# A change to a kernel

A Trainium2 kernel in Tile. Each change is traced through the code before it is run; then its result is given, and at the end why.

## The inputs

From the reference program:

~~~python
D_MODEL = 1024
BATCH = 1
SEQ = 1024
DEPTH = 2
CTX_LEN = 256
GRID_W = 64
D_MIX = D_MODEL
EPS = 1e-6
A_HEADS = 4
A_DK = 128
A_DV = 128
A_QK_WIDTH = A_HEADS * A_DK
A_WIDTH = A_HEADS * A_DV
A_CONV = 5
A_CHUNK = 64
B_HEADS = 4
B_NOPE = 64
B_ROPE = 32
B_V = 64
B_Q_LORA = 192
B_KV_LORA = 128
B_WIDTH = B_HEADS * B_V
B_QBLOCK = 128
ROPE_THETA = 10000.0
C_WIDTH = D_MIX - A_WIDTH - B_WIDTH
C_CONV = 3
IN_SIZES = (A_QK_WIDTH, A_QK_WIDTH, A_WIDTH, A_WIDTH, 2 * A_HEADS, 2 * A_HEADS,
            B_Q_LORA, B_KV_LORA + B_ROPE, B_WIDTH,
            C_WIDTH, C_WIDTH, C_WIDTH, C_WIDTH)
N_IN = sum(IN_SIZES)
kernel_name = "hybrid_parallel_heads_dit_block"
F32 = jnp.float32
_drawn_inputs = setup_inputs
def setup_inputs(seed: int = 0) -> dict:
    key = jax.random.key(seed)
    ks = jax.random.split(key, 20)
    nrm = lambda k, shape, s: jax.random.normal(k, shape, F32) * s
    x = nrm(ks[0], (BATCH, SEQ, D_MODEL), 1.0)
    c = nrm(ks[1], (BATCH, D_MODEL), 1.0)
    ctx = nrm(ks[2], (BATCH, CTX_LEN, D_MODEL), 1.0)
    c_ctx = nrm(ks[3], (D_MODEL,), 1.0)
    w_ada = nrm(ks[4], (DEPTH, D_MODEL, 3 * D_MODEL), 0.5 * D_MODEL ** -0.5)
    b_ada = nrm(ks[5], (DEPTH, 3 * D_MODEL), 0.02)
    norm_g = 1.0 + nrm(ks[6], (DEPTH, D_MODEL), 0.1)
    w_in = nrm(ks[7], (DEPTH, D_MODEL, N_IN), D_MODEL ** -0.5)
    gdn_conv = nrm(ks[8], (DEPTH, A_CONV, 2 * A_QK_WIDTH + A_WIDTH), A_CONV ** -0.5)
    gdn_a_log = jnp.log(jax.random.uniform(ks[9], (DEPTH, 2, A_HEADS), F32, 1.0, 16.0))
    dt = jnp.exp(jax.random.uniform(ks[10], (DEPTH, 2, A_HEADS), F32, math.log(1e-3), math.log(1e-1)))
    gdn_dt_bias = dt + jnp.log(-jnp.expm1(-dt))
    gdn_norm_g = 1.0 + nrm(ks[11], (DEPTH, A_DV), 0.1)
    mla_q_norm_g = 1.0 + nrm(ks[12], (DEPTH, B_Q_LORA), 0.1)
    mla_w_qb = nrm(ks[13], (DEPTH, B_Q_LORA, B_HEADS * (B_NOPE + B_ROPE)), B_Q_LORA ** -0.5)
    mla_kv_norm_g = 1.0 + nrm(ks[14], (DEPTH, B_KV_LORA), 0.1)
    mla_w_kvb = nrm(ks[15], (DEPTH, B_KV_LORA, B_HEADS * (B_NOPE + B_V)), B_KV_LORA ** -0.5)
    conv_w = nrm(ks[16], (DEPTH, C_CONV, C_WIDTH), C_CONV ** -0.5)
    w_out = nrm(ks[17], (DEPTH, D_MIX, D_MODEL), D_MIX ** -0.5)
    final_norm_g = 1.0 + nrm(ks[18], (D_MODEL,), 0.1)
    return {"x": x, "c": c, "ctx": ctx, "c_ctx": c_ctx, "w_ada": w_ada, "b_ada": b_ada,
            "norm_g": norm_g, "w_in": w_in, "gdn_conv": gdn_conv, "gdn_a_log": gdn_a_log,
            "gdn_dt_bias": gdn_dt_bias, "gdn_norm_g": gdn_norm_g, "mla_q_norm_g": mla_q_norm_g,
            "mla_w_qb": mla_w_qb, "mla_kv_norm_g": mla_kv_norm_g, "mla_w_kvb": mla_w_kvb,
            "conv_w": conv_w, "w_out": w_out, "final_norm_g": final_norm_g}
def setup_inputs(seed=0):
    import zlib
    import numpy as np
    out = dict(_drawn_inputs(seed))
    spreads = {}
    factors = {'ctx': 4.294,
     'c_ctx': 5.896,
     'gdn_norm_g': 2.864,
     'mla_q_norm_g': 8.0,
     'mla_w_qb': 4.418,
     'mla_kv_norm_g': 8.0}
    for name, (base, spread) in spreads.items():
        noise = np.random.default_rng([zlib.crc32(name.encode()), seed]).standard_normal(out[name].shape)
        drawn = base * np.exp(spread * noise) if base else spread * noise
        out[name] = __import__('jax').numpy.asarray(drawn.astype(out[name].dtype))
    for name, factor in factors.items():
        out[name] = (out[name] * factor).astype(out[name].dtype)
    return out
~~~

## The kernel

This version passes the check below. Parts that the changes do not touch are left out, as marked.

~~~python
from contextlib import ExitStack
import concourse.bass as bass
import concourse.tile as tile
from concourse import mybir
from concourse._compat import with_exitstack
F32 = mybir.dt.float32
F32R = mybir.dt.float32r
ACTF = mybir.ActivationFunctionType
ALU = mybir.AluOpType
AX = mybir.AxisListType
D = 1024
KD = 8
NT = 10
NX = 8
TOK = 1280
# ... lines 16 to 22 stand in the diff
@with_exitstack
def kernel_body(
    ctx: ExitStack,
    tc: tile.TileContext,
    x: bass.AP,
    ctx_in: bass.AP,
    cvec: bass.AP,
    w_ada: bass.AP,
    b_ada: bass.AP,
    vecs: bass.AP,
    w_blk: bass.AP,
    w_ab: bass.AP,
    gdn_a_log: bass.AP,
    gdn_dt_bias: bass.AP,
    mla_w_qb: bass.AP,
    mla_w_kvb: bass.AP,
# ... lines 39 to 44 stand in the diff
    DEPTH = w_ada.shape[0]
    sb = ctx.enter_context(tc.tile_pool(name="sb", bufs=1))
    ps = ctx.enter_context(tc.tile_pool(name="ps", bufs=1, space=bass.MemoryType.PSUM))
    dr = ctx.enter_context(tc.tile_pool(name="dr", bufs=1, space=bass.MemoryType.DRAM))
    BUFS = {"B16": 7, "B4": 2, "W8": 2, "T5": 5, "P4": 4, "P2": 7, "sm": 4, "h5": 2, "br": 1, "st": 8}
    def st(shape, tag, dtype=F32, name=None):
        return sb.tile(shape, dtype, tag=tag, name=name or tag, bufs=BUFS[tag])
    def const(shape, name, dtype=F32):
        return sb.tile(shape, dtype, tag=name, name=name, bufs=1)
    def bank():
        return ps.tile([128, 512], F32, tag="b", name="bank", bufs=8)
    def dram(shape, name):
        return dr.tile(shape, F32, tag=name, name=name, bufs=1)
    V, A, P, T, S = nc.vector, nc.scalar, nc.gpsimd, nc.tensor, nc.sync
    def bc(ap, n):
        return ap.unsqueeze(2).to_broadcast([ap.shape[0], ap.shape[1], n])
    def split(raw, hi, lo, eng=V):
        A.activation(out=hi, in_=raw, func=ACTF.Copy)
        eng.tensor_tensor(out=lo, in0=raw, in1=hi.bitcast(F32), op=ALU.subtract)
    def copy_a(out, in_):
        A.activation(out=out, in_=in_, func=ACTF.Copy)
    def mm3(outp, pairs):
        n = len(pairs)
        for q, (lh, rh) in enumerate(pairs):
            T.matmul(outp, lhsT=lh, rhs=rh, start=q == 0, stop=q == n - 1)
    class Sched:
# ... lines 71 to 73 left out
        def add(self, *gens):
            for g in gens:
                self.lanes.append([self.now, g])
# ... lines 77 to 82 left out
        def tick(self, dt):
            self.now += dt
            for lane in list(self.lanes):
                if lane[0] <= self.now:
                    d = next(lane[1], self)
                    if d is self:
                        self.lanes.remove(lane)
                    else:
                        lane[0] = self.now + (3.0 if d is None else d)
        def until(self, cond):
            n = 0
            while not cond():
                self.tick(1.0)
                n += 1
                assert n < 3000
    sch = Sched()
    class Flags(dict):
        def put(self, key, delay=0.0):
            self[key] = sch.now + delay
        def ok(self, *keys):
            return all(k in self and self[k] <= sch.now for k in keys)
    ccol = st([128, 2, KD], "sm", name="ccol")
    S.dma_start(out=ccol, in_=cvec)
    cst = const([128, C_END], "cst")
    ident = cst[:, C_ID:C_ID + 128]
    cos = cst[:, C_COS:C_COS + 128].rearrange("p (t f) -> p t f", t=8)
    sin = cst[:, C_SIN:C_SIN + 128].rearrange("p (t f) -> p t f", t=8)
    half = const([128, NT], "half")
    P.memset(half, 0.5)
    nhalf = const([128, 4], "nhalf")
    P.memset(nhalf, -0.5)
# ... lines 114 to 120 stand in the diff
    mm_d = dram([NT, 128, 4, 128], "mm_d")
    e_d = dram([NT, 128, 4, 128], "e_d")
    nn_d = dram([NT, 128, 2, 4, 128], "nn_d")
    qk_d = dram([NT, 128, 2, 4, 128], "qk_d")
    o_d = dram([NT, 128, 4, 128], "o_d")
    xs_d = dram([NT, 128, D], "xs_d")
    row_d = dram([3, 80, 128], "row_d")
    mb_d = dram([NT, 4, 128, 32], "mb_d")
    blk_o = dram([3, 2, 4, 4, 128, 32], "blk_o")
    csl = const([128, KD, 32], "csl")
    gt = {nm: const([128, NT, 8], nm) for nm in ("beta", "gc", "negeg", "bco", "bd", "gtot")}
# ... lines 132 to 139 left out
    P.memset(csl, 0.0)
    LY = [dict(A2=const([128, 2, KD], f"A2{l}"), B2=const([128, 2, KD], f"B2{l}"), col=const([128, 102], f"col{l}"),
               gate=dram([2, D], f"gate_d{l}")) for l in range(DEPTH)]
    def vectors(l):
        S.dma_start(out=LY[l]["col"], in_=vecs[l])
    csum = cst[:, C_SUM:C_SUM + 32]
    class Ada:
# ... lines 147 to 156 left out
        def bias(self, q):
# ... lines 158 to 161 left out
        def close(self, third, q, pm, brow=None):
# ... lines 163 to 171 left out
            p3 = pc[:, 0:4].rearrange("p (b t) -> p b t", b=2)
# ... lines 173 to 211 left out
        S.dma_start(out=xt, in_=x_src(l, i))
# ... lines 213 to 216 left out
        A.activation(out=jk, in_=xt, func=ACTF.Square, accum_out=s2)
# ... lines 218 to 222 left out
    def h_tile(l, i, xn, h):
# ... lines 224 to 226 left out
        for q in range(2):
            pt = bank()
# ... lines 229 to 231 left out
            for k in range(4):
                kk = 4 * q + k
                A.activation(out=hm[:, k], in_=pt[:, k * 128:(k + 1) * 128], func=ACTF.Identity,
                             scale=y["A2"][:, t, kk:kk + 1], bias=y["B2"][:, t, kk:kk + 1])
            hi, lo = (w[:, 4 * q:4 * q + 4, off:off + 128] for w in h)
# ... lines 237 to 239 left out
    A.activation(out=csl[:, :, 0:2].rearrange("p k t -> p t k"), in_=ccol, func=ACTF.Silu)
# ... lines 241 to 246 left out
    S.dma_start(out=cst[:, 0:C_UP], in_=cst_in[:, 0:C_UP])
# ... lines 248 to 254 left out
    def load_w(l, c0):
        wr = st([128, KD, 128], "P4", name="wr")
        S.dma_start(out=wr, in_=w_blk[l, (c0 - (O_ZB - O_AB if c0 >= O_ZB else 0)) // 128])
# ... lines 258 to 262 left out
    for l in range(DEPTH):
        last = l == DEPTH - 1
        n_act = NX if last else NT
        col = LY[l]["col"]
        wm, wmf = [], Flags()
        def load_mla(ahead=2):
            wm.extend(st([128, KD, N_AB], "B16", F32R, name=f"wm_{w}") for w in ("hi", "lo"))
            def get(k2):
                wr = st([128, 2, N_AB], "P4", name="wr")
# ... lines 272 to 274 left out
            for k2 in range(4):
                yield 2.0
                kk = slice(2 * k2, 2 * k2 + 2)
# ... lines 278 to 281 left out
        def rope(dst, i, nh):
            x0, x1 = dst[..., 0::2], dst[..., 1::2]
            t = st([128, 4, 4, 16], "sm", name="rt")
            cb = cos[:, i:i + 1, :].to_broadcast([128, nh, 16])
            sb_ = sin[:, i:i + 1, :].to_broadcast([128, nh, 16])
            P.tensor_tensor(t[:, 0, 0:nh], x0, cb, ALU.mult)
            P.tensor_tensor(t[:, 1, 0:nh], x1, sb_, ALU.mult)
            P.tensor_tensor(t[:, 2, 0:nh], x0, sb_, ALU.mult)
            P.tensor_tensor(t[:, 3, 0:nh], x1, cb, ALU.mult)
            P.tensor_tensor(x0, t[:, 0, 0:nh], t[:, 1, 0:nh], ALU.subtract)
            P.tensor_tensor(x1, t[:, 2, 0:nh], t[:, 3, 0:nh], ALU.add)
# ... lines 293 to 312 left out
        def to_rows(src, slot):
            pr = bank()
# ... lines 315 to 364 left out
        class Block:
# ... lines 366 to 370 left out
            def split(self):
                self.w = split_w(self.wr)
            def mm(self, g):
                t0, n = GROUPS[g]
                pb = bank()
# ... lines 376 to 383 left out
        def conv(pad, taps, hi):
            acc = st([128, PADW], "T5", name="acc")
# ... lines 386 to 397 left out
        def conv_block(nm, h):
            n_tok = 1024 if (last and nm == "q") else TOK
            hi = 1026 if n_tok == 1024 else 1286
            base = {"q": 0, "k": 4, "v": 8}[nm] + h
            hold = {}
            def post0(b):
# ... lines 404 to 411 left out
                acc = conv(pad, [t * 12 + base for t in range(5)], hi)
# ... lines 413 to 418 left out
            def src(i):
# ... lines 420 to 423 left out
            def post1(b):
# ... lines 425 to 429 left out
                for g, t0, n, _ in parts(n_tok):
                    pt = bank()
                    i0, m = t0 // 128, n // 128
                    for i in range(m):
                        T.transpose(pt[:, i * 128:(i + 1) * 128], src(i0 + i), ident)
                    p3 = pt[:, 0:n].rearrange("p (i d) -> p i d", i=m)
# ... lines 436 to 448 left out
                if nm == "k" and h == 3:
                    r2 = st([128, 4, NT], "h5", name="r2")
# ... lines 451 to 470 left out
        def z_block(base, j, dst):
            hold = {}
            def post_g(b, g):
                t0, n = GROUPS[g]
# ... lines 475 to 486 left out
        def c_block(j, part):
            hi = 1026 if last else 1286
            def post0(b):
                pr = parts(n_tok_a)
# ... lines 491 to 504 left out
                else:
                    acc = keep["a"]
# ... lines 507 to 538 left out
        def prep_q(i):
# ... lines 540 to 548 left out
            pq = bank()
# ... lines 550 to 555 left out
        def base_inverse(bt, tiles):
            while not prepped.ok("rows", *tiles):
                yield 1.0
            i0 = min(tiles[0], NT - 4) if len(tiles) == 4 else 2
# ... lines 560 to 575 left out
            for k in range(31, 0, -1):
                w = 32 - k
                pr = st([128, 256], "sm", name="pr")
# ... lines 579 to 587 left out
        def merge(i, bt, tl):
# ... lines 589 to 634 left out
            for q, (d, a, e) in enumerate(prs):
                fn = copy_a if q % 2 else (lambda o, n: V.tensor_copy(out=o, in_=n))
# ... lines 637 to 647 left out
            for h in range(4):
                for d in range(2):
                    a, e = 64 * d, 64 * (1 - d)
                    T.matmul(n23[a:a + 64, h, :], lhsT=Z2[e:e + 64, h, :], rhs=N[e:e + 64, d, h, e:e + 64],
                             start=True, stop=True, tile_position=(e, a))
            for d in range(2):
                a, e = 64 * d, 64 * (1 - d)
                copy_a(N[a:a + 64, d, :, e:e + 64], n23[a:a + 64])
# ... lines 656 to 659 left out
        def run_blocks(blocks, hooks):
            n = len(blocks)
            for q in range(n):
# ... lines 663 to 665 left out
                for n_g, (g, _, w, _) in enumerate(parts(b.n_tok)):
# ... lines 667 to 669 left out
                if q + 2 < n:
                    blocks[q + 2].split()
                if q + 3 < n:
                    blocks[q + 3].load()
                if q == n - 2:
                    load_qkv()
                b.post0(b)
# ... lines 677 to 698 stand in the diff
                yield 1.0
# ... lines 700 to 705 stand in the diff
            yield 3.0
            pt = bank()
            T.transpose(pt[:, 0:128], mk[:, 0:128], ident)
            T.transpose(pt[0:32, 128:256], mk[:, 128:160], ident)
            cs = slice(i * 128, (i + 1) * 128)
            copy_a(ckv[0][:, cs], pt[:, 0:128])
            copy_a(pes[64:96, cs], pt[0:32, 128:256])
# ... lines 713 to 747 stand in the diff
        bl += [conv_block("v", h) for h in range(4)]
        bl += [z_block(O_ZA, j, za_d) for j in range(2, 4)] + [z_block(O_ZB, j, zb_d) for j in range(2)]
        todo = [8, 9] * last + [i for i in range(NT) if i < NX or not last]
        def mla_next():
            i = todo.pop(0)
            mla_tile(i)
            sch.tick(3.7)
        def fill(cond):
            while not cond():
                if todo and wmf.ok(0) and hdone.ok(todo[0]):
                    mla_next()
                else:
                    sch.tick(1.0)
                    assert sch.now < 1e4, (l, todo, hdone, wmf)
        free = Flags()
        def adas():
            yield from Ada(l, (2,)).lane()
            if not last:
# ... lines 766 to 822 left out
        S.dma_start(out=dtb[:, 0], in_=gdn_dt_bias[l].rearrange("a b -> (a b)").partition_broadcast(128))
        S.dma_start(out=dtb[:, 1], in_=gdn_a_log[l].rearrange("a b -> (a b)").partition_broadcast(128))
# ... lines 825 to 851 left out
        def start_prep():
            sch.pool([prep(i) for bt in batches for i in bt], 1)
        def start_base():
# ... lines 855 to 857 left out
            sch.add(bases())
        def start_merge():
            todo_m = list(merges)
            def worker(first):
                while todo_m:
                    if first or (len(based) == 3 and free.ok("ada", "q")):
                        yield from todo_m.pop(0)
                    else:
                        yield 1.0
            sch.add(worker(True), worker(False))
        def start_kv():
            sch.pool([kv_lane(i) for i in range(NT)], 3)
        sch.add(gates_())
        if last:
            sch.add(adas())
        run_blocks(bl, {4: start_prep, 5: start_base, 9: start_prep_q, 8: start_merge, 21: start_kv})
        sch.until(lambda: len(kvf) == NT)
        wk, ckv, pes = qkv["wk"], qkv["c"], qkv["pe"]
# ... lines 876 to 882 stand in the diff
            wv = wk[:, :, 256:512]
            mm3(pv[:, 0:256], ((ckv[0][:, cs], wv[:, 0]), (ckv[1][:, cs], wv[:, 0]), (ckv[0][:, cs], wv[:, 1])))
            copy_a(vx[:, i], pv[:, 0:256])
        def k_pair(h0):
            ws = wk[:, :, 64 * h0:64 * h0 + 128]
            for g in (2, 0, 1):
                t0, n = GROUPS[g]
                cs = slice(t0, t0 + n)
                pk = bank()
                mm3(pk[:, 0:n], ((ws[:, 0], ckv[0][:, cs]), (ws[:, 0], ckv[1][:, cs]), (ws[:, 1], ckv[0][:, cs])))
                for r in range(2):
                    h = h0 + r
                    hi, lo = (kh[:, h, cs], kl[:, h, cs]) if g < 2 else (kc[:, 0, h, :], kc[:, 1, h, :])
# ... lines 896 to 970 stand in the diff
        def rslot():
            rpos["n"] = (rpos["n"] + 1) % 14
            return ring[rpos["n"] // 8][:, rpos["n"] % 8]
        seen = {}
        recurred = Flags()
        def recur(d):
            Sd = ring[1][:, 6 + d]
            def load(i):
                ld = {}
                for nm, src in (("vr", vr_d[i]), ("n", nn_d[i, :, d]), ("kt", kt_d[i])):
                    ld[nm] = rslot()
                    S.dma_start(out=ld[nm], in_=src)
                if i < n_act:
                    ld["qk"] = rslot()
                    S.dma_start(out=ld["qk"], in_=qk_d[i, :, d])
                    if i != order[d][0]:
                        ld["qd"] = rslot()
                        S.dma_start(out=ld["qd"], in_=row_d[1, i * 8 + g0:i * 8 + g0 + 4, :].partition_broadcast(128))
                return ld
            g0 = 4 * d
            nxt = None
            for s, i in enumerate(order[d]):
                if nxt is None:
                    while not merged.ok(i):
                        yield 1.0
                    nxt = load(i)
                    yield 3.0
                ld = nxt
                nxt = None
                need_o = i < n_act
                qd = ld.get("qd")
                X = ld["vr"]
                if s:
                    p3 = bank().rearrange("p (h f) -> p h f", h=4)
# ... lines 1005 to 1024 left out
                for h in range(4):
                    T.matmul(d3[:, h], lhsT=ld["kt"][:, h], rhs=vd[:, h], start=True, stop=True)
                if need_o:
                    o3 = bank().rearrange("p (h f) -> p h f", h=4)
                    for h in range(4):
                        if s:
                            T.matmul(o3[:, h], lhsT=qd[:, h], rhs=Sd[:, h], start=True, stop=False)
                        T.matmul(o3[:, h], lhsT=ld["qk"][:, h], rhs=vv[:, h], start=not s, stop=True)
                if s:
                    for h in range(4):
                        V.scalar_tensor_tensor(out=Sd[:, h], in0=Sd[:, h], scalar=gtot[:, i, g0 + h:g0 + h + 1], in1=d3[:, h],
                                               op0=ALU.mult, op1=ALU.add)
                else:
                    V.tensor_copy(out=Sd, in_=d3)
                if need_o:
                    ot = st([128, 4, 128], "P2", name="ot")
                    if i in seen:
                        S.dma_start(out=ot, in_=o_d[i])
                        V.tensor_tensor(out=ot, in0=o3, in1=ot, op=ALU.add)
                    else:
                        copy_a(ot, o3)
                    S.dma_start(out=o_d[i], in_=ot)
                    seen[i] = True
                if s + 1 < NT and merged.ok(order[d][s + 1]):
                    nxt = load(order[d][s + 1])
# ... lines 1050 to 1063 stand in the diff
        wof = Flags()
        def load_wo():
            while not recurred.ok(0, 1):
                yield 1.0
            for nm, src in (("gate_x", LY[l]["gate"][0]), ("gate_c", final_norm_g if last else LY[l]["gate"][1])):
                gates.append(st([128, D], "B4", name=nm))
                S.dma_start(out=gates[-1], in_=src.partition_broadcast(128))
            for q in range(2):
                wh = st([128, KD, 512], "B16", F32R, name="wo_hi")
                wl = st([128, KD, 512], "B16", F32R, name="wo_lo")
                yield from load_wo_half(q, wh, wl)
# ... lines 1075 to 1094 stand in the diff
            so = st([128, 4], "st", name="so")
            jk = st([128, 128], "h5", name="jk4")
            for h in range(4):
                A.activation(out=jk, in_=ot[:, h], func=ACTF.Square, accum_out=so[:, h:h + 1])
            V.scalar_tensor_tensor(out=so, in0=so, scalar=1.0 / 128, in1=s_2[:, :, i], op0=ALU.mult, op1=ALU.mult)
            P.tensor_scalar(so, so, 1.0, EPS, ALU.mult, ALU.add)
            P.tensor_tensor(so, so, nhalf[:, 0:4], ALU.pow)
# ... lines 1102 to 1104 left out
            pt = bank()
            for h in range(4):
                T.transpose(pt[:, h * 128:(h + 1) * 128], ot[:, h], ident)
            V.scalar_tensor_tensor(out=raw[:, 0:4, :], in0=pt.rearrange("p (h f) -> p h f", h=4), scalar=col[:, 74:75], in1=za,
                                   op0=ALU.mult, op1=ALU.mult)
            mix = st([128, 2, KD, 128], "W8", F32R, name="mix")
            split(raw[:, 0:4], mix[:, 0, 0:4], mix[:, 1, 0:4])
            split(raw[:, 4:8], mix[:, 0, 4:8], mix[:, 1, 4:8], P)
# ... lines 1113 to 1115 left out
            for q in range(2):
                pw = bank()
                wh, wl = wo[q]
                mm3(pw, [(mix[:, a_, k], w_[:, k]) for a_, w_ in ((0, wh), (1, wh), (0, wl)) for k in range(KD)])
                cs = slice(512 * q, 512 * q + 512)
# ... lines 1121 to 1123 left out
                if last:
                    if q == 0:
                        sf = st([128, 2], "st", name="sf")
                    A.activation(out=tm, in_=xt[:, cs], func=ACTF.Square, scale=D ** -0.5, accum_out=sf[:, q:q + 1])
            if not last:
                S.dma_start(out=xs_d[i], in_=xt)
                return
            V.scalar_tensor_tensor(out=sf[:, 0:1], in0=sf[:, 0:1], scalar=EPS, in1=sf[:, 1:2], op0=ALU.add, op1=ALU.add)
            P.tensor_tensor(sf[:, 0:1], sf[:, 0:1], nhalf[:, 0:1], ALU.pow)
            for q in range(2):
                cs = slice(512 * q, 512 * q + 512)
                V.scalar_tensor_tensor(out=xt[:, cs], in0=xt[:, cs], scalar=sf[:, 0:1], in1=gates[1][:, cs], op0=ALU.mult, op1=ALU.mult)
                S.dma_start(out=out[0, i * 128:(i + 1) * 128, cs], in_=xt[:, cs])
        done, hdone, zpre = {}, Flags(), []
        fg = [finish(i) for i in act]
        hg.clear()
        def ahead(q):
            for lag in (2, 1, 0):
                if 0 <= q - lag < n_act:
                    next(fg[q - lag], None)
        def h_lane(i, nl):
            xn = x_norm(done[i], done[i] if i in act[6:9] else None)
            yield 2.0
            while grp(i) == 1 and not wof.ok(1):
                yield 1.0
            if grp(i) not in hg:
                hg[grp(i)] = alloc_h(grp(i))
# ... lines 1151 to 1178 stand in the diff
            if q < n_act + 2:
                sch.tick(10.4)
            if last:
                continue
            if q > n_act:
                zpre.append(split_w(zr))
            if n_act <= q < n_act + 2:
                zr = load_w(l + 1, O_ZA + 128 * (q - n_act))
            if q == n_act + 2:
                wof.put(1)
            sch.add(h_lane(act[q - 3], l + 1))
_OUTS = [((1, 1024, 1024), 'float32')]
def _constants():
    import numpy as np
    a = np.zeros((128, C_END), np.float32)
    a[:, C_ID:C_ID + 128] = np.eye(128)
    a[:, C_UP:C_UP + 128] = np.triu(np.ones((128, 128)))
    a[:, C_LO:C_LO + 128] = np.tril(np.ones((128, 128)))
    a[:, C_ONE:C_ONE + 128] = 1.0
    r = np.repeat(np.arange(16), 64).astype(np.float32)
    w = np.tile(np.arange(64), 16).astype(np.float32)
    inv = np.power(np.float32(10000.0), -np.arange(8, dtype=np.float32) / np.float32(8)).astype(np.float32)
    ang = np.concatenate([r[:, None] * inv, w[:, None] * inv], axis=-1).astype(np.float32)
# ... lines 1202 to 1213 stand in the diff
    depth = inputs["w_in"].shape[0]
    rows = np.zeros((depth, 102, 128), np.float32)
    rows[:, 0:60] = inputs["gdn_conv"].reshape(depth, 60, 128)
    rows[:, 60:68] = inputs["norm_g"].reshape(depth, 8, 128)
# ... lines 1218 to 1224 stand in the diff
    blocks = np.concatenate([w[..., 0:O_AB], w[..., O_ZB:]], axis=-1)
    given = {
        "x": inputs["x"],
        "ctx": inputs["ctx"],
        "cvec": np.stack([inputs["c"][0], inputs["c_ctx"]]).reshape(2, KD, 128).transpose(2, 0, 1),
        "w_ada": inputs["w_ada"],
        "b_ada": inputs["b_ada"],
        "vecs": rows.transpose(0, 2, 1),
        "w_blk": blocks.reshape(depth, 128, KD, -1, 128).transpose(0, 3, 1, 2, 4),
        "w_ab": w[..., O_AB:O_ZB],
# ... lines 1235 to 1241 stand in the diff
    import concourse.bacc as _bacc
    import concourse.tile as _tile
    from concourse import mybir as _mybir
    from concourse.bass_utils import run_bass_kernel_spmd as _run
    nc = _bacc.Bacc("TRN2", target_bir_lowering=False, num_devices=1)
    arrays, args = {}, []
    for name, a in _layout(inputs).items():
        arrays[f"in_{name}_dram"] = a
        args.append(nc.dram_tensor(f"in_{name}_dram", a.shape, _mybir.dt.from_np(a.dtype), kind="ExternalInput").ap())
    for i, (shape, dtype) in enumerate(_OUTS):
        dt = _mybir.dt.from_np(_np.dtype(dtype))
        args.append(nc.dram_tensor(f"out_{i}_dram", shape, dt, kind="ExternalOutput").ap())
# ... lines 1254 to 1258 left out
~~~

## The check

Each version is built for the chip and then run in the instruction-level simulator with its race detector on. The run must end, and the outputs must be finite and agree with the reference within bounds. A version can fail by a data race, a semaphore race, a deadlock, NaN or inf, wrong values, a read of memory that it has not written, or a refusal by the build. The simulator fills memory that was never written with NaN and refuses most reads of bytes that still belong to an earlier tile. Tile gives a tile its slot at its first write; tiles of one tag take their slots in the order in which the code first writes them, while other ready work may be reordered; a deadlock over slots is found when the kernel is built. The race detector takes semaphore waits and drains, with what follows from them, as order. Queue order serves between TensorE's matmuls and transposes, except in the row-tile case below; on another engine it does not order a compute instruction's write after an earlier compute instruction's read, whatever the distance. It also counts as data races, when nothing orders them, two engines on one PSUM bank and 32-partition quadrant, reads included; two matmuls from different row tiles of one tiling mode into one bank and quadrant; and two Pool instructions in which different Q7 cores both read or both write the same 16 partitions, the cores being counted from each operand's start partition. A wait on an engine's compute instruction covers its earlier compute instructions. Most reads of SBUF or PSUM bytes last written under another tensor's name are refused, padding included.

## Change 1, to the kernel above

~~~diff
--- before.py
+++ after.py
@@ -16,7 +16,7 @@
 EPS = 1e-6
 O_Q, O_K, O_V, O_ZA, O_AB, O_ZB, O_H, O_BG, O_CG, O_ZC = 0, 512, 1024, 1536, 2048, 2416, 2672, 2928, 3184, 3440
 N_AB = 368
-C_ID, C_SUM, C_UP, C_LO, C_ONE, C_COS, C_SIN, C_SEL, C_END = 0, 128, 160, 288, 416, 544, 672, 800, 1056
+C_ID, C_SUM, C_UP, C_LO, C_ONE, C_COS, C_SIN, C_END = 0, 128, 160, 288, 416, 544, 672, 800
 GROUPS = ((0, 512), (512, 512), (1024, 256))
 SEGS = ((0, 2, 1024), (1024, 1030, 256))
 PADW = 1288
@@ -39,6 +39,7 @@
     w_out: bass.AP,
     final_norm_g: bass.AP,
     cst_in: bass.AP,
+    rot_in: bass.AP,
     out: bass.AP,
 ):
     nc = tc.nc
@@ -114,7 +115,7 @@
     za_d = dram([4, 128, TOK], "za_d")
     zb_d = dram([2, 128, TOK], "zb_d")
     cx_d = dram([2, 128, TOK], "cx_d")
-    bx_d = dram([128, NT, 2, 128], "bx_d")
+    bx_d = dram([2, 128, TOK], "bx_d")
     mla_d = dram([NT, 128, 352], "mla_d")
     kt_d = dram([NT, 128, 4, 128], "kt_d")
     vr_d = dram([NT, 128, 4, 128], "vr_d")
@@ -677,22 +678,29 @@
         qkv = {}
         sc = 96.0 ** -0.5
         def load_qkv():
-            wq_r = st([128, 2, 384], "P4", name="wq_r")
-            S.dma_start(out=wq_r[:, 0], in_=mla_w_qb[l, 0:128, :])
-            S.dma_start(out=wq_r[0:64, 1], in_=mla_w_qb[l, 128:192, :])
+            wq_r = st([128, 2, 4, 128], "P4", name="wq_r")
+            hq = mla_w_qb[l].rearrange("p (h f) -> p h f", h=4)
+            S.dma_start(out=wq_r[:, 0, :, 0:96], in_=hq[0:128])
+            for r in range(2):
+                S.dma_start(out=wq_r[64 * r:64 * r + 64, 1, :, 0:96], in_=hq[128:192])
             wk_r = st([128, 512], "P2", name="wk_r")
             for w in range(2):
                 S.dma_start(out=wk_r[:, 256 * w:256 * w + 256].rearrange("p (h f) -> p h f", h=4),
                             in_=mla_w_kvb[l].rearrange("p (h s f) -> s p h f", h=4, s=2)[w])
-            wq = st([128, 2, 2, 384], "W8", F32R, name="wq")
-            for b_, m in ((0, 128), (1, 64)):
-                V.tensor_scalar(wq_r[0:m, b_], wq_r[0:m, b_], col[0:m, 75 + b_:76 + b_], sc, ALU.mult, ALU.mult)
-                split(wq_r[0:m, b_], wq[0:m, 0, b_], wq[0:m, 1, b_])
+            wq = st([128, 4, 4, 128], "W8", F32R, name="wq")
+            for b_ in range(2):
+                V.tensor_scalar(wq_r[:, b_, :, 0:96], wq_r[:, b_, :, 0:96], col[:, 75 + b_:76 + b_], sc, ALU.mult, ALU.mult)
+                P.tensor_scalar(wq_r[:, b_, :, 96:128:2], wq_r[:, b_, :, 65:96:2], -1.0, None, ALU.mult)
+                P.tensor_copy(out=wq_r[:, b_, :, 97:128:2], in_=wq_r[:, b_, :, 64:96:2])
+            split(wq_r[:, 0], wq[:, 0], wq[:, 1])
+            copy_a(wq[:, 2], wq_r[:, 1])
+            V.tensor_tensor(out=wq[0:64, 3], in0=wq_r[0:64, 1], in1=wq[0:64, 2].bitcast(F32), op=ALU.subtract)
+            P.memset(wq[64:128, 3].bitcast(F32), 0.0)
             wk = st([128, 2, 512], "P4", F32R, name="wk")
             V.tensor_scalar(wk_r, wk_r, col[:, 77:78], None, ALU.mult)
             split(wk_r, wk[:, 0], wk[:, 1])
             qkv.update(wq=wq, wk=wk)
-            sch.add(q_tile(act[0]))
+            sch.add(q_rows(qgs[0]))
         kvf = Flags()
         def kv_lane(i):
             while len(merged) < NT:
@@ -700,6 +708,7 @@
             if "c" not in qkv:
                 qkv["c"] = [st([128, TOK], "T5", F32R, name=f"ckv{w}") for w in range(2)]
                 qkv["pe"] = st([128, TOK], "T5", name="pes")
+                P.memset(qkv["pe"][96:97], 1.0)
             ckv, pes = qkv["c"], qkv["pe"]
             mk = st([128, 160], "P2", name="mk")
             S.dma_start(out=mk, in_=mla_d[i, :, 192:352])
@@ -713,35 +722,52 @@
             V.tensor_tensor(out=ckv[1][:, cs], in0=pt[:, 0:128], in1=ckv[0][:, cs].bitcast(F32), op=ALU.subtract)
             kvf.put(i)
         act = [i for i in (8, 9, 0, 1, 2, 3, 4, 5, 6, 7) if i < n_act]
-        Q = {}
-        def q_tile(i):
-            mq = st([128, 192], "P2", name="mq")
-            S.dma_start(out=mq, in_=mla_d[i, :, 0:192])
+        qgs = [g for g in (2, 0, 1) if g < 2 or not last]
+        QA, Q = {}, {}
+        def q_rows(g):
+            t0, n = GROUPS[g]
+            i0, m = t0 // 128, n // 128
+            mqs = []
+            for j in range(0, m, 2):
+                mqs.append(st([128, 2, 192], "P2", name="mq"))
+                S.dma_start(out=mqs[-1], in_=mla_d[i0 + j:i0 + j + 2, :, 0:192].rearrange("i p f -> p i f"))
+            rot = None
+            if g < 2:
+                rot = st([128, 512], "P2", name="rot")
+                S.dma_start(out=rot[64:128], in_=rot_in[:, t0:t0 + n])
             yield 3.0
-            pt = bank()
-            T.transpose(pt[:, 0:128], mq[:, 0:128], ident)
-            T.transpose(pt[0:64, 128:256], mq[:, 128:192], ident)
-            qa = st([128, 2, 2, 128], "P2", F32R, name="qa")
-            for b_, m in ((0, 128), (1, 64)):
-                src = pt[0:m, b_ * 128:b_ * 128 + 128]
-                copy_a(qa[0:m, 0, b_], src)
-                V.tensor_tensor(out=qa[0:m, 1, b_], in0=src, in1=qa[0:m, 0, b_].bitcast(F32), op=ALU.subtract)
-            yield 2.0
-            pq = bank()
-            mm3(pq[:, 0:384], [(qa[0:m, a_, b_], qkv["wq"][0:m, w_, b_]) for b_, m in ((0, 128), (1, 64)) for a_, w_ in ((0, 0), (1, 0), (0, 1))])
-            qs = st([128, 4, 96], "P2", name="qs")
-            copy_a(qs.rearrange("p h f -> p (h f)"), pq[:, 0:384])
-            if i < NX:
-                rope(qs[:, :, 64:96], i, 4)
-            yield 6.0
-            pt = bank()
-            for h in range(4):
-                T.transpose(pt[0:96, h * 128:(h + 1) * 128], qs[:, h, :], ident)
-            qt = st([128, 2, 4, 128], "P4", F32R, name="qt")
-            p3 = pt[0:96].rearrange("p (h f) -> p h f", h=4)
-            copy_a(qt[0:96, 0], p3)
-            V.tensor_tensor(out=qt[0:96, 1], in0=p3, in1=qt[0:96, 0].bitcast(F32), op=ALU.subtract)
-            Q[i] = dict(qt=qt, sums=st([128, 4, 3], "st", name="sums"), P={}, PT={}, o={})
+            pt0, pt1 = bank(), bank()
+            for j in range(m):
+                T.transpose(pt0[:, j * 128:(j + 1) * 128], mqs[j // 2][:, j % 2, 0:128], ident)
+                T.transpose(pt1[0:64, j * 128:(j + 1) * 128], mqs[j // 2][:, j % 2, 128:192], ident)
+            qa = st([128, 2, 512], "T5", F32R, name="qa")
+            qb = st([128, 512], "P2", F32R, name="qb")
+            copy_a(qa[:, 0, 0:n], pt0[:, 0:n])
+            copy_a(qb[0:64, 0:n], pt1[0:64, 0:n])
+            V.tensor_tensor(out=qa[:, 1, 0:n], in0=pt0[:, 0:n], in1=qa[:, 0, 0:n].bitcast(F32), op=ALU.subtract)
+            V.tensor_tensor(out=qb[64:128, 0:n], in0=pt1[0:64, 0:n], in1=qb[0:64, 0:n].bitcast(F32), op=ALU.subtract)
+            QA[g] = (qa, qb, rot)
+        def q_head(g, h):
+            n = GROUPS[g][1]
+            qa, qb, rot = QA[g]
+            wq = qkv["wq"]
+            pq = bank()[:, 0:n]
+            mm3(pq, [(wq[:, 0, h], qa[:, 0, 0:n]), (wq[:, 0, h], qa[:, 1, 0:n]), (wq[:, 1, h], qa[:, 0, 0:n]),
+                     (wq[:, 2, h], qb[:, 0:n]), (wq[:, 3, h], qb[:, 0:n])])
+            qt = st([128, 2, 512], "P4", F32R, name="qt")
+            hi, lo = qt[:, 0, 0:n], qt[:, 1, 0:n]
+            w = 96 if rot is None else 64
+            copy_a(hi[0:w], pq[0:w])
+            V.tensor_tensor(out=lo[0:w], in0=pq[0:w], in1=hi[0:w].bitcast(F32), op=ALU.subtract)
+            if rot is not None:
+                r1 = st([128, 512], "P2", name="r1")
+                r2 = st([128, 512], "P2", name="r2")
+                V.tensor_tensor(out=r1[64:96], in0=pq[64:96], in1=rot[64:96], op=ALU.mult)
+                V.tensor_tensor(out=r2[64:96], in0=pq[96:128], in1=rot[96:128], op=ALU.mult)
+                P.tensor_tensor(r1[64:96], r1[64:96], r2[64:96], ALU.add)
+                copy_a(hi[64:96], r1[64:96])
+                P.tensor_tensor(lo[64:96], r1[64:96], hi[64:96].bitcast(F32), ALU.subtract)
+            Q[g, h] = dict(qt=qt, nm=st([128, 4], "st", name="nm"))
         z2 = [z_block(O_ZA, j, za_d) for j in range(2)]
         bl = [conv_block(nm, h) for nm in ("k", "q") for h in range(4)]
         bl += [c_block(j, q) for j in range(2) for q in range(4)]
@@ -876,7 +902,8 @@
         kh = st([128, 4, 1024], "B16", F32R, name="kh")
         kl = st([128, 4, 1024], "B16", F32R, name="kl")
         kc = st([128, 2, 4, 256], "W8", F32R, name="kc")
-        vx = st([128, NT, 256], "B16", name="vx")
+        vt = st([128, 8, 512], "B16", name="vt")
+        vx = vt[:, 0:5].rearrange("p a (b f) -> p (a b) f", b=2)
         def v_tile(i):
             cs = slice(i * 128, (i + 1) * 128)
             pv = bank()
@@ -896,75 +923,84 @@
                     pr = pk[64 * r:64 * r + 64, 0:n]
                     copy_a(hi[0:64], pr)
                     V.tensor_tensor(out=lo[0:64], in0=pr, in1=hi[0:64].bitcast(F32), op=ALU.subtract)
-                    copy_a(hi[64:96], pes[64:96, cs])
+                    copy_a(hi[64:97], pes[64:97, cs])
                     (V if h < 2 else P).tensor_tensor(out=lo[64:96], in0=pes[64:96, cs], in1=hi[64:96].bitcast(F32), op=ALU.subtract)
-        def a_parts(i):
-            return [(g, t0, n) for g, (t0, n) in enumerate(GROUPS) if i < NX or g == 2]
-        def a_scores(i, h):
-            q = Q[i]
-            qt = q["qt"]
-            pr = a_parts(i)
+        def a_keys(g):
+            return [8, 9] if g == 2 else list(range(NT))
+        def key_tile(h, kt):
+            if kt < NX:
+                return kh[:, h, kt * 128:(kt + 1) * 128], kl[:, h, kt * 128:(kt + 1) * 128]
+            return kc[:, 0, h, (kt - NX) * 128:(kt - NX + 1) * 128], kc[:, 1, h, (kt - NX) * 128:(kt - NX + 1) * 128]
+        def a_max(g, h, j):
+            q = Q[g, h]
             mx = st([128, 4], "st", name="mx")
-            banks = []
-            for g, t0, n in pr:
+            for gk, (t0, n) in enumerate(GROUPS):
+                if g == 2 and gk < 2:
+                    continue
                 pb = bank()
-                kk = (kh[0:96, h, t0:t0 + n], kl[0:96, h, t0:t0 + n]) if g < 2 else (kc[0:96, 0, h, :], kc[0:96, 1, h, :])
-                mm3(pb[:, 0:n], ((qt[0:96, 0, h], kk[0]), (qt[0:96, 1, h], kk[0]), (qt[0:96, 0, h], kk[1])))
-                V.tensor_reduce(mx[:, g:g + 1], pb[:, 0:n], AX.X, ALU.max)
-                banks.append(pb)
-            g0 = pr[0][0]
-            nm = st([128, 1], "st", name="nm")
-            V.tensor_reduce(nm, mx[:, g0:3], AX.X, ALU.max, negate=True)
-            p = st([128, TOK], "T5", name="prob")
-            for (g, t0, n), pb in zip(pr, banks):
-                A.activation(out=p[:, t0:t0 + n], in_=pb[:, 0:n], func=ACTF.Exp, bias=nm, scale=1.0, accum_out=q["sums"][:, h, g:g + 1])
-            q["P"][h] = p
-        def a_trans(i, h):
-            q = Q[i]
-            p = q["P"].pop(h)
-            pb = st([128, TOK], "T5", name="probT")
-            for g, t0, n in a_parts(i):
-                pT = bank()
-                for k in range(n // 128):
-                    T.transpose(pT[:, k * 128:(k + 1) * 128], p[:, t0 + k * 128:t0 + (k + 1) * 128], ident)
-                if g == 1:
-                    V.tensor_copy(out=pb[:, t0:t0 + n], in_=pT[:, 0:n])
-                else:
-                    copy_a(pb[:, t0:t0 + n], pT[:, 0:n])
-            q["PT"][h] = pb
-        def a_pv(i, pair):
-            q = Q[i]
-            kts = list(range(NT)) if i < NX else [8, 9]
-            if pair == 0:
-                q["po"] = bank()
-            o3 = q["po"].rearrange("p (w f) -> p w f", w=4)
-            for kt in kts:
+                T.matmul(pb[:, 0:n], lhsT=q["qt"][0:96, 0, j * 128:(j + 1) * 128],
+                         rhs=kh[0:96, h, t0:t0 + n] if gk < 2 else kc[0:96, 0, h, :], start=True, stop=True)
+                V.tensor_reduce(mx[:, gk:gk + 1], pb[:, 0:n], AX.X, ALU.max)
+            V.tensor_reduce(q["nm"][:, j:j + 1], mx[:, 2 if g == 2 else 0:3], AX.X, ALU.max, negate=True)
+        def a_shift(g, h):
+            q = Q[g, h]
+            n = GROUPS[g][1]
+            pn = bank()
+            for j in range(n // 128):
+                T.transpose(pn[0:1, j * 128:(j + 1) * 128], q["nm"][:, j:j + 1], ident)
+            copy_a(q["qt"][96:97, 0, 0:n], pn[0:1, 0:n])
+        def a_scores(u, kts):
+            g, pair = u["g"], u["pair"]
+            n = GROUPS[g][1]
+            pts = [st([128, 2, 512], "T5", name="probT") for _ in range(2)]
+            for kk, kt in enumerate(kts):
+                for r in range(2):
+                    h = 2 * pair + r
+                    qt = Q[g, h]["qt"]
+                    hi, lo = key_tile(h, kt)
+                    pb = bank()[:, 0:n]
+                    mm3(pb, [(hi[0:97], qt[0:97, 0, 0:n]), (hi[0:96], qt[0:96, 1, 0:n]), (lo[0:96], qt[0:96, 0, 0:n])])
+                    A.activation(out=pts[r][:, kk, 0:n], in_=pb, func=ACTF.Exp)
+                sch.tick(0.0028 * n)
+            return pts
+        def a_pv(u, kts, pts):
+            g, pair = u["g"], u["pair"]
+            n = GROUPS[g][1]
+            keys = a_keys(g)
+            if "po" not in u:
+                u["po"] = bank()
+            for kk, kt in enumerate(kts):
                 for r in range(2):
                     hh = 2 * pair + r
-                    T.matmul(o3[64 * r:64 * r + 64, pair, :], lhsT=vx[:, kt, hh * 64:hh * 64 + 64],
-                             rhs=q["PT"][hh][:, kt * 128:(kt + 1) * 128], start=kt == kts[0], stop=kt == kts[-1],
-                             tile_position=(0, 64 * r))
-            if pair == 1:
-                sm = st([128, 4], "st", name="smr")
-                g0 = a_parts(i)[0][0]
-                V.tensor_reduce(sm, q["sums"][:, :, g0:3], AX.X, ALU.add)
-                V.reciprocal(out=sm, in_=sm)
-                q["sm"] = sm
-        def a_out(i):
-            q = Q.pop(i)
-            o3 = q["po"].rearrange("p (w f) -> p w f", w=4)
-            p4 = bank()
-            T.transpose(p4[0:4, 0:128], q["sm"], ident)
-            r4 = st([4, 128], "h5", name="r4")
-            copy_a(r4, p4[0:4, 0:128])
-            zb = st([128, 2, 128], "sm", name="zb")
-            S.dma_start(out=zb, in_=zb_d[:, :, i * 128:(i + 1) * 128].rearrange("b p t -> p b t"))
-            yield 3.0
-            for w in range(2):
-                T.matmul(o3[:, 2 + w, :], lhsT=cst[0:4, C_SEL + 128 * w:C_SEL + 128 * w + 128], rhs=r4, start=True, stop=True)
-            V.tensor_tensor(out=zb, in0=o3[:, 2:4, :], in1=zb, op=ALU.mult)
-            V.tensor_tensor(out=zb, in0=o3[:, 0:2, :], in1=zb, op=ALU.mult)
-            S.dma_start(out=bx_d[:, i], in_=zb)
+                    T.matmul(u["po"][64 * r:64 * r + 64, 0:n], lhsT=vx[:, kt, hh * 64:hh * 64 + 64], rhs=pts[r][:, kk, 0:n],
+                             start=kt == keys[0], stop=kt == keys[-1], tile_position=(0, 64 * r))
+            for r in range(2):
+                acc = vt[:, 5 + r, 0:n]
+                ab_ = [pts[r][:, kk, 0:n] for kk in range(2)]
+                if kts[0] == keys[0]:
+                    ins = [(ab_[0], ab_[1])]
+                else:
+                    ins = [(acc, ab_[0]), (acc, ab_[1])]
+                for a0, a1 in ins:
+                    if r:
+                        P.tensor_tensor(acc, a0, a1, ALU.add)
+                    else:
+                        V.tensor_tensor(out=acc, in0=a0, in1=a1, op=ALU.add)
+        def a_out(u):
+            g, pair = u["g"], u["pair"]
+            t0, n = GROUPS[g]
+            zb = st([128, 512], "P2", name="zb")[:, 0:n]
+            S.dma_start(out=zb, in_=zb_d[pair, :, t0:t0 + n])
+            yield 1.5
+            sm = bank()[:, 0:n]
+            for r in range(2):
+                T.matmul(sm[64 * r:64 * r + 64], lhsT=cst[:, C_ONE:C_ONE + 64], rhs=vt[:, 5 + r, 0:n], start=True, stop=True,
+                         tile_position=(0, 64 * r))
+            rc = vt[:, 7, 0:n]
+            V.reciprocal(out=rc, in_=sm)
+            V.tensor_tensor(out=rc, in0=u["po"][:, 0:n], in1=rc, op=ALU.mult)
+            P.tensor_tensor(zb, zb, rc, ALU.mult)
+            S.dma_start(out=bx_d[pair, :, t0:t0 + n], in_=zb)
         order = ([8, 9] + list(range(8)), [9, 8] + list(range(7, -1, -1)))
         ring = [st([128, 8, 4, 128], "B16", name=f"ring{q}") for q in range(2)]
         rpos = {"n": 0}
@@ -1050,14 +1086,40 @@
                 yield 2.0
             recurred.put(d)
         sch.add(recur(0), recur(1))
+        units = [dict(g=g, pair=p) for g in qgs for p in range(2)]
+        def heads(u):
+            return [(u["g"], 2 * u["pair"] + r) for r in range(2)]
+        def maxes(u):
+            for j in range(GROUPS[u["g"]][1] // 128):
+                for g, h in heads(u):
+                    yield a_max(g, h, j)
+        def warm(u, vs):
+            for g, h in heads(u):
+                q_head(g, h)
+            sch.tick(2.4)
+            mg = maxes(u)
+            for i in vs:
+                next(mg, None)
+                v_tile(i)
+                sch.tick(0.9)
+            for _ in mg:
+                sch.tick(0.6)
         k_pair(0)
         sch.tick(1.7)
-        for i in range(NT):
-            v_tile(i)
-            sch.tick(0.4)
+        sch.until(lambda: qgs[0] in QA)
+        warm(units[0], range(8 if last else 5))
         k_pair(2)
-        sch.until(lambda: act[0] in Q)
-        units = [(i, h) for i in act for h in range(4)]
+        sch.tick(1.7)
+        if last:
+            for i in (8, 9):
+                v_tile(i)
+            sch.tick(0.8)
+        else:
+            warm(units[1], range(5, NT))
+            sch.add(q_rows(0))
+        for u in units[:1 if last else 2]:
+            for gh in heads(u):
+                a_shift(*gh)
         nu = len(units)
         wo = []
         gates = []
@@ -1075,20 +1137,18 @@
                 wo.append((wh, wl))
             wof.put(0, 3.0)
         def load_wo_half(q, wh, wl):
-            for k2 in range(4):
-                kk = slice(2 * k2, 2 * k2 + 2)
-                wr = st([128, 2, 512], "P4", name="wr")
-                S.dma_start(out=wr, in_=w_out[l, 256 * k2:256 * k2 + 256, 512 * q:512 * q + 512].rearrange("(k p) f -> p k f", p=128))
-                yield 3.0
-                for j in range(2):
-                    split(wr[:, j], wh[:, 2 * k2 + j], wl[:, 2 * k2 + j], P)
-                    yield 1.5
+            for k in range(KD):
+                wr = st([128, 512], "P2", name="wr")
+                S.dma_start(out=wr, in_=w_out[l, 128 * k:128 * k + 128, 512 * q:512 * q + 512])
+                yield 1.5
+                split(wr, wh[:, k], wl[:, k], P)
+                yield 1.5
         def finish(i):
             raw = st([128, KD, 128], "P4", name="raw")
             ot = st([128, 4, 128], "P2", name="ot2")
             za = st([128, 4, 128], "P2", name="za")
             S.dma_start(out=ot, in_=o_d[i])
-            S.dma_start(out=raw[:, 4:6, :], in_=bx_d[:, i])
+            S.dma_start(out=raw[:, 4:6, :], in_=bx_d[:, :, i * 128:(i + 1) * 128].rearrange("b p t -> p b t"))
             S.dma_start(out=raw[:, 6:8, :], in_=cx_d[:, :, i * 128:(i + 1) * 128].rearrange("b p t -> p b t"))
             S.dma_start(out=za, in_=za_d[:, :, i * 128:(i + 1) * 128].rearrange("b p t -> p b t"))
             yield 3.0
@@ -1151,28 +1211,48 @@
             yield from h_tile(nl, i, xn, hg[grp(i)])
             hdone.put(i, 1.0)
         sch.add(load_wo())
-        for u in range(nu + 3):
-            if u < nu:
-                i, h = units[u]
-                n = act.index(i) + 1
-                a_scores(i, h)
-                if h == 0 and n < n_act:
-                    sch.add(q_tile(act[n]))
-                if h == 3 and n < n_act:
-                    sch.until(lambda: act[n] in Q)
-            sch.tick(1.7)
-            if 2 <= u and u - 2 < nu and units[u - 2][1] % 2 == 1:
-                i, h = units[u - 2]
-                a_pv(i, h // 2)
-                if h == 3:
-                    sch.add(a_out(i))
-            if 1 <= u <= nu:
-                a_trans(*units[u - 1])
-            if u in (nu - 5, nu - 2, nu + 1):
-                sch.until(lambda: len(recurred) == 2)
-                ahead((u - nu + 5) // 3)
-            sch.tick(1.8)
-        sch.until(lambda: wof.ok(0) and not Q)
+        prev = None
+        for x_, u in enumerate(units):
+            g = u["g"]
+            keys = a_keys(g)
+            steps = [keys[q:q + 2] for q in range(0, len(keys), 2)]
+            warmed = 1 if last else 2
+            nxt = units[x_ + 1] if warmed <= x_ + 1 < nu else None
+            mg = maxes(nxt) if nxt else None
+            for q, kts in enumerate(steps):
+                pts = a_scores(u, kts)
+                if prev:
+                    a_pv(*prev)
+                    if prev[0] is not u:
+                        sch.add(a_out(prev[0]))
+                        for gh in heads(prev[0]):
+                            Q.pop(gh)
+                    sch.tick(0.0035 * GROUPS[prev[0]["g"]][1])
+                prev = (u, kts, pts)
+                if nxt:
+                    if q == 0:
+                        sch.until(lambda: nxt["g"] in QA)
+                        for gh in heads(nxt):
+                            q_head(*gh)
+                        sch.tick(2.4)
+                        if nxt["pair"] == 1 and nxt["g"] == 0:
+                            sch.add(q_rows(1))
+                    many = 8 if len(steps) == 1 else (0, 2, 3, 3, 0)[q]
+                    for _ in range(many):
+                        next(mg)
+                        sch.tick(0.6)
+                    if q == len(steps) - 1:
+                        for gh in heads(nxt):
+                            a_shift(*gh)
+                if x_ == nu - 1 and q in (1, 3):
+                    sch.until(lambda: len(recurred) == 2)
+                    ahead(q // 2)
+        a_pv(*prev)
+        sch.add(a_out(prev[0]))
+        Q.clear()
+        ahead(2)
+        sch.tick(1.8)
+        sch.until(lambda: wof.ok(0))
         for q in range(3, n_act + 3):
             ahead(q)
             next(fg[q - 3], None)
@@ -1202,12 +1282,10 @@
     for off, fn in ((C_COS, np.cos), (C_SIN, np.sin)):
         t = fn(ang).astype(np.float32).reshape(8, 128, 16)
         a[:, off:off + 128] = t.transpose(1, 0, 2).reshape(128, 128)
-    for q in range(2):
-        for m in range(128):
-            a[2 * q + m // 64, C_SEL + 128 * q + m] = 1.0
+    rot = np.concatenate([np.repeat(fn(ang), 2, axis=1).T for fn in (np.cos, np.sin)]).astype(np.float32)
     for t in range(2):
         a[t::32, C_SUM + t] = 1.0
-    return a
+    return a, rot
 def _layout(inputs):
     import numpy as np
     inputs = {name: np.asarray(a) for name, a in inputs.items()}
@@ -1218,7 +1296,7 @@
     rows[:, 68:74] = inputs["conv_w"].reshape(depth, 6, 128)
     rows[:, 74] = inputs["gdn_norm_g"]
     rows[:, 75] = inputs["mla_q_norm_g"][:, 0:128]
-    rows[:, 76, 0:64] = inputs["mla_q_norm_g"][:, 128:192]
+    rows[:, 76] = np.tile(inputs["mla_q_norm_g"][:, 128:192], (1, 2))
     rows[:, 77] = inputs["mla_kv_norm_g"]
     rows[:, 78:102] = inputs["b_ada"].reshape(depth, 24, 128)
     w = inputs["w_in"].reshape(depth, KD, 128, -1).transpose(0, 2, 1, 3)
@@ -1235,7 +1313,7 @@
     }
     for name in ("gdn_a_log", "gdn_dt_bias", "mla_w_qb", "mla_w_kvb", "w_out", "final_norm_g"):
         given[name] = inputs[name]
-    given["cst"] = _constants()
+    given["cst"], given["rot"] = _constants()
     return {name: np.ascontiguousarray(a) for name, a in given.items()}
 def kernel(**inputs):
     import numpy as _np
~~~

### Trace

1. Hunks in order.
 - Constants: C_SEL is dropped and C_END becomes 800; a `rot_in` argument is added.
 - `bx_d` becomes [2, 128, TOK].
 - `load_qkv`: `wq_r` (P4) is padded to 128 columns per head, `wq` (W8) becomes [128, 4, 4, 128], `wk` stays in P4.
 - `kv_lane`: row 96 of `pes` is set to 1.0.
 - `q_tile` becomes `q_rows` (qa in T5; mq, qb, rot in P2) and `q_head` (qt in P4, r1/r2 in P2, nm in st).
 - `vt` (B16) holds vx in 0:5, sums in 5 and 6, scratch in 7.
 - `k_pair` copies 33 rows, 64:97.
 - `a_max`, `a_shift`, `a_scores`, `a_pv` and `a_out` are new forms; probT sits in T5, zb in P2.
 - `units`, `warm` and the order of k_pair, v_tile and maxes change.
 - `load_wo_half` moves wr from P4 to P2; `finish` reads the new `bx_d`.
 - The main loop is rewritten; the host layout gains rot and a tiled q-norm row.

2. Tile bytes per tag. P4: `wq_r` 2·4·128·4 = 4096, qt 2·512·4 = 4096, equal to wk's 4096. P2: rot, qb, r1, zb and wr are 2048, mq is 1536. T5: qa and probT are 4096, under 5120 for TOK. W8: wq is 16·128·4 = 8192, as kc. B16: vt is 8·512·4 = 16384, as kh. No slot grows.

3. Are all bytes of wq written before q_head reads them? Columns 0:96 of both `wq_r` parts come from DMAs, the second part twice, at rows 0:64 and 64:128. Columns 96:128:2 and 97:128:2 come from the two Pool lines. `split(wq_r[:, 0], wq[:, 0], wq[:, 1])` and `copy_a(wq[:, 2], ...)` fill 128 rows; `wq[0:64, 3]` and the memset of 64:128 complete part 3. With qb holding hi in 0:64 and lo in 64:128, part 2 gives w_hi·(hi+lo) and part 3 gives w_lo·hi. That is the three-term product.

4. Is the rotation right? For even f, column 96+f holds −x1 (source 65::2); for odd f it holds x0 (source 64::2). r1 = x·cos, r2 = the swapped column·sin, which gives x0·cos − x1·sin and x1·cos + x0·sin. Host rot stacks cos in rows 0:32 and sin in 32:64, loaded at partitions 64:96 and 96:128. The two VectorE multiplies take one PSUM and one SBUF input each, legal by the Trainium skill's PSUM page, which limits VectorE to one PSUM tensor input.

5. Row 96. `copy_a(q["qt"][96:97, 0, 0:n], pn[0:1, 0:n])` writes −max before the K = 97 product, and `copy_a(hi[64:97], pes[64:97, cs])` supplies 1.0 on the key side. `a_max` reads rows 0:96 only, so it does not need row 96. The rounding of the shift is common to all keys of a query and cancels in the division.

6. T5 in the main loop: two probT of the previous step, two of the current, one qa, in all 5 of 5. qa of group 0 has its last read at the q_head of unit (0,1), before `sch.add(q_rows(1))`. This count fits.

7. P4 has `"P4": 4`. Take layer 0, where `last` is false (DEPTH 2), so qgs = [2, 0, 1]. Units begin (2, pair 0), (2, pair 1). Before the warm code the live P4 tile is wk, written in load_qkv and read by k_pair and by v_tile through `wv = wk[:, :, 256:512]`.
 - `k_pair(0)` reads wk.
 - `warm(units[0], range(5))`: q_head(2,0) and q_head(2,1) write two qt. Live: wk, qt0, qt1, three slots. v_tile 0 to 4 run.
 - `k_pair(2)` reads wk.
 - `warm(units[1], range(5, NT))`: its first lines call q_head(2,2) and q_head(2,3), writing qt2 and qt3. qt2 takes the fourth slot.
 - qt3 needs a fifth. Could qt0 or qt1 be gone? Their later readers are `a_shift(*gh)` after both warms and `a_scores(u, kts)` in the main loop. They stay.
 - Could wk be gone? v_tile 5 to 9 stand after the q_heads inside the same warm. It stays until v_tile(9).

8. Can v_tile 5 to 9 be reordered ahead of qt3's first write, freeing wk? They do not read qt3, so the question is their PSUM tiles. In warm the loop emits `next(mg, None)` then `v_tile(i)`. maxes goes j outer, heads inner:
 - i = 5: a_max(2, 2, 0), then v_tile(5). Neither needs qt3; both can go.
 - i = 6: a_max(2, 3, 0). Its `pb = bank()` is first written by a matmul whose lhsT is `q["qt"][0:96, 0, ...]` of head 3, that is qt3. v_tile(6) then takes `pv = bank()`.
 All banks share tag "b", whose tiles are first written in code order. v_tile(6)'s pv cannot be first written before a_max(2,3,0)'s pb, and eight banks do not relax that order.

9. The chain is closed. qt3's first write, `copy_a(hi[0:w], pq[0:w])`, waits for a P4 slot. The slots are held by wk, qt0, qt1 and qt2. wk is released by v_tile(9), which follows v_tile(6). v_tile(6) waits in tag "b" for pb of a_max(2,3,0), which reads qt3. qt0 and qt1 need scores whose banks come later still in tag "b"; qt2's last readers are later too. No line in the cycle depends on timing of the generators: q_head, maxes and v_tile are called directly in warm.

10. The last layer, for comparison: warm(units[0], range(8)) with wk makes three P4 tiles; v_tile 8 and 9 follow and no second warm runs. Later, two current qt and two next qt make four. Only the non-last layer overflows, and it is built first.

11. Remaining places. `a_out`: both halves of sm are column tiles at partitions 0 and 64, quadrants apart; reciprocal and product each read one PSUM tensor. `bx_d` is written as [pair, :, t0:t0+n] and read across pairs in finish, with all a_out lanes added before; shapes agree at [128, 2, 128]. In load_wo_half, P2 wr is written and split in turn. The mla_d rows read by q_rows(2), tiles 8 and 9, are written in lines left out. No refusal by operand rule appears in these lines.

12. Weighing: the operand, layout and arithmetic checks close. The P4 count of five live tiles in four slots, locked by the bank order in step 8, occurs on every schedule and while the kernel is being built, before any value can be computed. The forecast is a slot deadlock in layer 0's second warm.

Verdict before the run: it deadlocks (chance of passing: 6 in 100).

### Result

The version deadlocked.

~~~text
DeadlockException: Deadlock detected!
Tile brow_10124 (needed by I-10125, InstDMACopy from kernel.py::161) is waiting for a slot of tag 'br' of pool 'sb' (bufs=1); all of that tag's slots are held by brow_9952.
Tile qt_5896 (needed by I-5897, InstActivation from kernel.py::66) is waiting for a slot of tag 'P4' of pool 'sb' (bufs=4); all of that tag's slots are held by qt_5705, qt_5715, qt_5886, wk_5472.
If the tiles on a line above must be live at the same time, raise bufs= for their tag or give some of them another tag.
  line 1332, in kernel: with _tile.TileContext(nc, schedule_with_timeline_sim=True) as tc:
~~~

## Trying a fix

Steps 7 to 9 found this fault: qt_5896 is head 3's tile; `qt_5705`, `qt_5715`, `qt_5886` and `wk_5472` fill the four P4 slots. A repair must put every v_tile before the second warm's q_heads. The brow line names tag `br`, likely stalled behind this.

~~~diff
--- before.py
+++ after.py
@@ -1108,5 +1108,5 @@
         sch.tick(1.7)
         sch.until(lambda: qgs[0] in QA)
-        warm(units[0], range(8 if last else 5))
+        warm(units[0], range(8 if last else NT))
         k_pair(2)
         sch.tick(1.7)
@@ -1116,5 +1116,5 @@
             sch.tick(0.8)
         else:
-            warm(units[1], range(5, NT))
+            warm(units[1], ())
             sch.add(q_rows(0))
         for u in units[:1 if last else 2]:
~~~

All ten v_tile calls and both k_pair calls now precede head 2's and head 3's q_head, so wk can be released and four qt tiles fill P4 exactly. In the main loop two current and two next qt again make four. The last layer keeps its order. The risk is what the deadlock hid: brow on its own account, likely P2 pressure near finish, and any race or wrong value in the new attention code, none of which has yet run. Chance of passing: 60 in 100.

The patched version passed the check.

The pass confirms that running the v_tiles first removes the slot cycle, and that the `br` wait, guessed from left-out lines, fell with it; the patched version was not run on a chip. The patch cures the fault for the check and gives up interleaving v_tiles 5 to 9 with the second unit's maxes. The try's "must put every v_tile before" is too strong: `"P4": 5`, if space allows, would also break this cycle.

## Why change 1 failed

The deciding rule comes from the check: a tile takes its slot at its first write, and tiles of one tag are first written in code order. So `wk` can be freed only by readers that do not stand behind the waiting `qt`, in that tag or in the banks' tag. Before the change, `sch.until(lambda: act[0] in Q)` stood after every v_tile and `k_pair(2)`, and one `qt` held all four heads.

On a chip. The build stops while the instructions are being ordered, so no program exists and nothing reaches a chip.

The trace in hindsight. Steps 7 to 9 decided it and hold in their count and in the lock through tag "b".

Step 7 is false in "Their later readers are `a_shift(*gh)`": `a_shift` reads `nm` and writes row 96 of `qt`; `a_scores` is the reader. The slot stays held either way.

Step 11 is false in "with all a_out lanes added before": the last unit's is added after the loop, after `ahead(0)` and `ahead(1)`. Those read tiles 8 and 9, or 0 and 1 in the last layer, which belong to earlier units. The patched version keeps this order and passed.

To carry over. When a change makes tiles per head in a tag that a longer-lived weight tile shares, count the live tiles at each first write, including the weight's remaining readers in code order. Then check whether another tag's first-write order, here that of the PSUM banks, stops those readers from running earlier.
